# A change to a kernel

A Trainium2 kernel in Tile. Each change is traced through the code before it is run; then its result is given, and at the end why.

## The inputs

From the reference program:

~~~python
D_MODEL = 2048
BATCH = 1
SEQ = 256
DEPTH = 1
S5_WIDTH = D_MODEL // 2
S5_GROUP = 16
S5_GROUPS = S5_WIDTH // S5_GROUP
S5_STATE = 64
S5_DT_MIN = 0.001
S5_DT_MAX = 0.1
DN_HEADS = 8
DN_DK = 128
DN_DV = 128
DN_QK_WIDTH = DN_HEADS * DN_DK
DN_V_WIDTH = DN_HEADS * DN_DV
DN_CONV = 4
DN_CHUNK = 64
DN_DT_MIN = 0.001
DN_DT_MAX = 0.1
FFN_DIM = 5632
FFN_CONV = 3
NORM_EPS = 1e-6
OFF_U = S5_WIDTH
OFF_QKV = OFF_U + 2 * DN_QK_WIDTH + DN_V_WIDTH
OFF_Z = OFF_QKV + DN_V_WIDTH
OFF_BETA = OFF_Z + DN_HEADS
OFF_ALPHA = OFF_BETA + DN_HEADS
OFF_GS = OFF_ALPHA + D_MODEL
N_IN = OFF_GS + D_MODEL
SPLITS = [OFF_U, OFF_QKV, OFF_Z, OFF_BETA, OFF_ALPHA, OFF_GS]
HEAD_DIM_A = 64
HQ_A = 16
HKV_A = 4
GQA_GROUP = HQ_A // HKV_A
WINDOW = 128
ROPE_THETA = 10000.0
H_B = 4
DK_B = D_MODEL // 2 // H_B
DV_B = D_MODEL // H_B
GK_RANK = 16
GK_NORMALIZER = 16.0
CHUNK = 64
D_FF = ((8 * D_MODEL // 3 + 255) // 256) * 256
CONV_WIDTH = 3
EPS = 1e-6
Q_A = HQ_A * HEAD_DIM_A
QK_B = H_B * DK_B
def setup_inputs(seed=0):
    out = dict(first_inputs(seed))
    for name, value in second_inputs(seed + 1).items():
        if name != "x":
            out[name + "_2"] = value
    return out
def setup_inputs(seed=0):
    import zlib
    import numpy as np
    out = dict(_drawn_inputs(seed))
    spreads = {}
    factors = {'mix_norm_w': 3.919,
     's5_log_dt': 35.352,
     's5_a_re': 64.0,
     's5_a_im': 35.064,
     's5_b_re': 48.536,
     's5_b_im': 50.488,
     's5_c_re': 49.088,
     's5_c_im': 49.408,
     'dn_norm_w': 7.907,
     'ffn_norm_w': 3.538,
     'mix_norm_pre_2': 5.133,
     'mix_norm_post_2': 8.0,
     'attn_sinks_2': 64.0,
     'b_gk_2': 4.35,
     'gla_norm_2': 8.0,
     'ffn_norm_pre_2': 21.259,
     'ffn_norm_post_2': 34.486,
     'conv_b_2': 21.312}
    for name, (base, spread) in spreads.items():
        noise = np.random.default_rng([zlib.crc32(name.encode()), seed]).standard_normal(out[name].shape)
        drawn = base * np.exp(spread * noise) if base else spread * noise
        out[name] = jnp.asarray(drawn.astype(out[name].dtype))
    for name, factor in factors.items():
        out[name] = (out[name] * factor).astype(out[name].dtype)
    return out
~~~

## The kernel

This version passes the check below. Parts that the changes do not touch are left out, as marked.

~~~python
import numpy as np
import concourse.bass as bass
import concourse.tile as tile
from concourse import mybir
F32 = mybir.dt.float32
F32R = mybir.dt.float32r
I32 = mybir.dt.int32
A = mybir.AluOpType
AF = mybir.ActivationFunctionType
PSUM = bass.MemoryType.PSUM
DRAM = bass.MemoryType.DRAM
P = 128
L = 256
DM = 2048
KT = DM // P
EPS = 1e-6
NEG = -1.0e30
MAGIC = 12582912.0
PI2 = float(np.float32(6.2831849))
HALF_FF = 22
class Job:
    def __init__(self, name, kt, groups, form="F", k0=0):
        self.name, self.kt, self.groups, self.form, self.k0 = name, kt, groups, form, k0
def _pair(base, n):
    return [[base + 2 * i, base + 2 * i + 1] for i in range(n // 2)]
# ... lines 26 to 59 left out
SOURCE = {
# ... lines 61 to 73 left out
JOB_SRC = {j: s for s, js in SOURCE.items() for j in js}
def chunk_list(job):
    out = []
    for gi, g in enumerate(job.groups):
        step = 8 if len(g) == 2 else 16
        for k in range(0, job.kt, step):
            out.append((gi, k, min(step, job.kt - k)))
    return out
def pack_offsets():
    off, sizes = {}, {}
    for j in job_list():
        src = JOB_SRC[j.name]
        at = sizes.get(src, 0)
        for gi, k, nk in chunk_list(j):
            off[j.name, gi, k] = at
            at += P * nk * P * len(j.groups[gi])
        sizes[src] = at
    return off, sizes
QA_HEADS = [0, 4, 1, 5, 2, 6, 3, 7, 8, 12, 9, 13, 10, 14, 11, 15]
def tile_columns(src, w):
    if src == "w_in":
        pad = np.zeros((w.shape[0], P), w.dtype)
        pad[:, 0:8] = w[:, 5120:5128]
        pad[:, 32:40] = w[:, 5128:5136]
        return [w[:, :1024], pad, w[:, 1024:5120], w[:, 5136:]]
    if src == "w_in_2":
        pad = np.zeros((w.shape[0], P), w.dtype)
        pad[:, :16] = w[:, 5632:5648]
        qa = w[:, :1024].reshape(-1, 16, 64)[:, QA_HEADS].reshape(-1, 1024)
        return [qa, w[:, 1024:5632], pad, w[:, 5648:]]
    return [w]
# ... lines 105 to 125 left out
def cols(v):
    return np.ascontiguousarray(v.reshape(-1, P).T)
def taps(w):
    k, c = w.shape
    return w.reshape(k, c // P, P).transpose(2, 1, 0).reshape(P, -1)
def rows8(v):
    out = np.zeros((P, 1), v.dtype)
    out[:8, 0] = v
    return out
PV = [
# ... lines 136 to 139 left out
PV_OFF = {}
# ... lines 141 to 144 left out
PV_N = _n
def s5_state(v):
    return np.ascontiguousarray(v.reshape(32, P).T)
def s5_blocks(v):
    out = np.zeros((2, 64, 32, 2, 16), v.dtype)
    v = v.reshape(32, 2, 64, 16)
    for e in range(2):
        out[e, :, :, e, :] = v[:, e].transpose(1, 0, 2)
    return out.reshape(P, 1024)
def constants():
# ... lines 155 to 161 left out
    c0 = np.concatenate([c["ident"], c["ones"], z], 1)
    tri = np.where(i[:, None] <= i[None, :], 0.0, NEG)
    a = [tri, np.zeros((P, P))]
    for n in (16, 32, 64):
        bi, bj = i[:, None] // n, i[None, :] // n
        a.append(-((bi == bj + 1) & (bi % 2 == 1)).astype(np.float32))
    a.append(np.broadcast_to(2 * np.arange(P), (P, P)))
    ca = np.concatenate(a, 1).astype(np.float32)
    q, kk = i[:, None], i[None, :]
    m = [np.where(kk > q, 0.0, NEG), np.where(kk <= q, 0.0, NEG)]
    m.append(((q // 64 == kk // 64) & (q <= kk)).astype(np.float32))
# ... lines 173 to 180 left out
    inv = np.float32(10000.0) ** (-np.arange(0, 64, 2, dtype=np.float32) / np.float32(64))
    m.append(inv[i % 32][:, None])
    cb = np.concatenate(m, 1).astype(np.float32)
    return c0, ca, cb
C0_N = 272
CA_N = 768
CB_N = 769
def pieces(v, n):
    out = []
    for _ in range(n):
        m, e = np.frexp(v)
        p = float(np.ldexp(np.trunc(m * 4096), e - 12))
        out.append(p)
        v -= p
    return out, float(v)
class StopBuild(Exception):
    pass
class Kern:
    def __init__(self, tc, ap, taps=None, stop=None):
        self.tc, self.ap, self.nc = tc, ap, tc.nc
        self.taps, self.stop = taps or {}, stop
        self.V, self.S, self.G, self.T = self.nc.vector, self.nc.scalar, self.nc.gpsimd, self.nc.tensor
        self.off, _ = pack_offsets()
        self.jobs = {j.name: j for j in job_list()}
        self.bg = []
        self.rate = {}
        self.fg = []
        self.forced = {}
        self.pool_lo = 0
    def tt(self, out, a, b, op, eng=None):
        (eng or self.V).tensor_tensor(out=out, in0=a, in1=b, op=op)
    def ts(self, out, a, s1, op0, s2=None, op1=None, eng=None):
        kw = {} if op1 is None else dict(op1=op1)
        (eng or self.V).tensor_scalar(out=out, in0=a, scalar1=s1, scalar2=s2, op0=op0, **kw)
    def stt(self, out, a, s, b, op0, op1):
        self.V.scalar_tensor_tensor(out=out, in0=a, scalar=s, in1=b, op0=op0, op1=op1)
    def act(self, out, a, f, scale=1.0, bias=0.0, accum=None):
        kw = {} if accum is None else dict(accum_out=accum)
        self.S.activation(out, a, f, bias=bias, scale=scale, **kw)
    def dma(self, out, a):
        self.nc.sync.dma_start(out, a)
    def tap(self, name, t):
        if name in self.taps:
            self.dma(self.taps[name], t)
    def sbt(self, shape, dt=F32, tag=None, bufs=1, name=None):
        return self.sb.tile(shape, dt, tag=tag, bufs=bufs, name=name or tag)
    def bank(self, i):
        return self.banks[:, i]
    def pv(self, name, i=0, n=1):
        o, _ = PV_OFF[name]
        return self.pvt[:, o + i:o + i + n]
    def step(self):
        for lst in (self.fg, self.bg):
            for g in list(lst):
                try:
                    for _ in range(self.rate.get(id(g), 1)):
                        next(g)
                except StopIteration:
                    lst.remove(g)
    def finish(self, g, why):
        n = 0
        while g in self.bg or g in self.fg:
            self.step()
            n += 1
        if n:
            self.forced[why] = n
    def flush(self):
        while self.fg:
            for g in list(self.fg):
                try:
                    next(g)
                except StopIteration:
                    self.fg.remove(g)
    def spawn(self, g, rate=1):
        self.bg.append(g)
        self.rate[id(g)] = rate
        return g
    MOD_EVERY = {"up1a": 2, "dw1a": 3, "up1b": 2, "dw1b": 3, "qb": 2, "kb": 2, "vb": 2, "og": 2, "ga": 2, "gb": 2, "wba": 2, "wbb": 2}
    def plan(self, names):
# ... lines 260 to 262 left out
        for nm in names:
            j = self.jobs[nm]
            self.job_start[nm] = len(self.units)
            for ci, (gi, k, nk) in enumerate(chunk_list(j)):
                since += 1
                if (ci >= 4 or nm != "up1a") and mods < 96 and since >= self.MOD_EVERY.get(nm, 1 << 30):
                    self.units.append((len(self.chunks), None, 0, 0))
                    self.chunks.append((j, mods, None, 0, 0))
                    mods, since = mods + 1, 0
                nf = len(j.groups[gi])
# ... lines 273 to 279 left out
    def fetch(self, upto):
        while self.dma_at < min(upto, len(self.chunks)):
            j, gi, k, nk, nf = self.chunks[self.dma_at]
            n = nk * nf * P
            if k is None:
                t = self.sbt([P, DM], F32, "raw", self.RAWB, "raw")
                self.dma(t, self.ap["wmod"][gi * P:gi * P + P])
# ... lines 287 to 295 left out
    def split(self, upto):
        while self.split_at < min(upto, len(self.units)):
            u = self.split_at
            c, k, a, nk = self.units[u]
            self.fetch(c + self.RAWB)
            if k is None:
                r = self.raws[c]
                m = self.chunks[c][1]
# ... lines 304 to 317 left out
    def run(self, name, rhs, evac, ready=None):
        if name not in self.job_start:
            raise StopBuild
        j = self.jobs[name]
        u = self.job_start[name]
        T = self.T
        cur = None
        while u < len(self.units) and self.chunks[self.units[u][0]][0] is j:
            c, k, a, nk = self.units[u]
            if k is None:
                self.split(u + 1)
                u += 1
                continue
            _, gi, _, _, nf = self.chunks[c]
            self.split(u + self.HB - 1)
            if k == 0:
                cur = self.pmain.tile([P, 2, 512], F32, tag="main", bufs=2, name="main")
            hi, lo = self.his.pop(u), self.los.pop(u)
            w = nf * P
            st = 4 // nf
            for b in range(0, nk, st):
                if ready is not None:
                    while not ready(k + min(nk, b + st) - 1):
                        self.step()
                        self.forced[name] = self.forced.get(name, 0) + 1
                for kk in range(b, min(nk, b + st)):
                    x = rhs(k + kk)
                    first, last = k + kk == 0, k + kk == j.kt - 1
                    if j.form == "F":
                        for f in range(nf):
                            s = slice(kk * w + f * P, kk * w + f * P + P)
                            T.matmul(cur[:, f, :], hi[:, s], x, start=first, stop=False)
                            T.matmul(cur[:, f, 0:L], lo[:, s], x[:, 0:L], start=False, stop=last)
                    else:
                        s = slice(kk * w, kk * w + w)
                        for h in range(2):
                            xh, xl = x[:, h * P:h * P + P], x[:, L + h * P:L + h * P + P]
                            T.matmul(cur[:, h, :w], xh, hi[:, s], start=first, stop=False)
                            T.matmul(cur[:, h, :w], xh, lo[:, s], start=False, stop=False)
                            T.matmul(cur[:, h, :w], xl, hi[:, s], start=False, stop=last)
                self.step()
            u += 1
            if k + nk == j.kt:
                self.fg.append(evac(gi, cur))
    def halves(self, ps, nf=2, out=None):
        lo = self.sbt([P, 2, L], F32, "evlo", 1, "evlo")
        out = self.sbt([P, 2, L], F32, "ev", 3, "ev") if out is None else out
        self.S.copy(lo[:, :nf], ps[:, :nf, L:])
        self.tt(out[:, :nf], ps[:, :nf, :L], lo[:, :nf], A.add)
        return out
    def rsqrt(self, y, x, t):
        self.ts(t.bitcast(I32), x.bitcast(I32), 1, A.logical_shift_right)
        self.ts(y.bitcast(I32), t.bitcast(I32), -1.0, A.mult, 1597463007.0, A.add)
        self.ts(x, x, -0.5, A.mult)
        for _ in range(4):
            self.tt(t, y, y, A.mult)
            self.tt(t, t, x, A.mult)
            self.stt(y, t, 1.5, y, A.add, A.mult)
    def roundn(self, out, a, m=MAGIC, eng=None):
        self.ts(out, a, m, A.add, m, A.subtract, eng)
    def exp(self, out, x, n, t):
# ... lines 379 to 389 left out
        self.stt(out, t, 1.0, x, A.add, A.mult)
    def turns(self, th, tmp, hi=None):
        c, rest = pieces(1.0 / (2.0 * np.pi), 2)
        h, l, p, r, acc = tmp[:5]
# ... lines 394 to 396 left out
        self.stt(acc, th, rest, acc, A.mult, A.add)
        first = True
        for a, k in ((l, c[0]), (h, c[1]), (h, c[0])):
            self.ts(p, a, k, A.mult)
            self.roundn(r, p)
            self.tt(p, p, r, A.subtract)
            if hi is not None:
                self.roundn(r, p, 192.0)
                self.tt(p, p, r, A.subtract)
                if first:
                    self.ts(hi, r, 0.0, A.add)
                else:
                    self.tt(hi, hi, r, A.add)
                first = False
            self.tt(acc, acc, p, A.add)
            yield
        if hi is not None:
            self.roundn(r, hi)
            self.tt(hi, hi, r, A.subtract)
# ... lines 416 to 419 left out
    def token_rows(self, bank, col, acc, n=1):
        for h in range(2):
            self.T.matmul(bank[:, col + h:col + h + 1], acc[:, h * P:h * P + P], self.ones[:, 0:1], start=True, stop=True)
    def spread(self, bank, at, r, dg):
        for h in range(2):
            self.ts(dg[:, h], self.ident, r[:, h:h + 1], A.mult)
        for h in range(2):
            self.T.matmul(bank[:, at + h * P:at + h * P + P], self.ones, dg[:, h], start=True, stop=True)
    def build(self, ctx):
        tc, ap = self.tc, self.ap
        self.RAWB, self.HB = 3, 4
        self.sb = ctx.enter_context(tc.tile_pool(name="sb", bufs=1))
        self.pmain = ctx.enter_context(tc.tile_pool(name="pmain", bufs=2, space=PSUM))
        self.pbg = ctx.enter_context(tc.tile_pool(name="pbg", bufs=1, space=PSUM))
        self.banks = self.pbg.tile([P, 4, 512], F32, name="banks")
        self.dr = ctx.enter_context(tc.tile_pool(name="dr", bufs=1, space=DRAM))
# ... lines 436 to 454 left out
    def dram(self, name, shape):
        return self.dr.tile(shape, F32, tag=name, name=name, bufs=1)
    def xrhs(self, k):
        return self.xs[:, k, :]
    def square_into(self, acc, x, sq, first, scale=None):
        n = x.shape[1]
        G = self.G
        for i in range(n):
            if first and i == 0:
                self.tt(acc, x[:, i], x[:, i], A.mult, G)
            else:
                self.tt(sq[:, i], x[:, i], x[:, i], A.mult, G)
                self.tt(acc, acc, sq[:, i], A.add, G)
    def split_scaled(self, k, x, w):
        hi, lo = self.xs[:, k, 0:L], self.xs[:, k, L:]
        self.act(hi, x, AF.Copy, scale=w)
        self.stt(lo, x, w, hi.bitcast(F32), A.mult, A.subtract)
    def split_into(self, dst, x, scale=1.0):
        hi, lo = dst[:, 0:L], dst[:, L:]
        self.act(hi, x, AF.Copy, scale=scale)
        if scale == 1.0:
            self.tt(lo, x, hi.bitcast(F32), A.subtract)
        else:
            self.stt(lo, x, scale, hi.bitcast(F32), A.mult, A.subtract)
    def rms_rows(self, bank, acc):
        self.token_rows(bank, 0, acc)
        self.rms_finish(bank[:, 0:2], bank)
    def rms_finish(self, sums, bank):
        sm = self.sm
        self.ts(sm[:, 0:2], sums, 1.0 / DM, A.mult, EPS, A.add)
        self.rsqrt(sm[:, 2:4], sm[:, 0:2], sm[:, 4:6])
        dg = self.sbt([P, 2, P], F32, "dg")
        self.spread(bank, 256, sm[:, 2:4], dg)
        self.S.copy(self.R, bank[:, 256:512])
    def rbc(self, n):
        return self.R.unsqueeze(1).to_broadcast([P, n, L])
    def block1(self):
        ap = self.ap
        V, S, G, T = self.V, self.S, self.G, self.T
        self.big = self.sbt([P, 11264], F32, "big")
        self.X = self.sbt([P, 4096], F32, "X")
        self.ys32 = self.sbt([P, 4096], F32, "ysp")
        self.small = self.sbt([P, 2048], F32, "small")
        self.tmp = self.sbt([P, 3584], F32, "tmp")
        self.pc = self.sbt([P, CB_N], F32, "pc")
        x = self.big[:, 0:4096].rearrange("p (k t) -> p k t", t=L)
        self.dma(x[:, 0:2], ap["x"][:, 0:2])
        self.dma(x[:, 2:4], ap["x"][:, 2:4])
        self.fetch(1)
        self.dma(x[:, 4:8], ap["x"][:, 4:8])
        self.dma(x[:, 8:16], ap["x"][:, 8:16])
        self.c0_load()
        self.fetch(2)
        sq = self.tmp[:, 0:2048].rearrange("p (k t) -> p k t", t=L)
        bk = [self.bank(2), self.bank(3)]
        for k in range(KT):
            self.split_scaled(k, x[:, k], self.pv("mixw", k))
            s = sq[:, k % 8]
            self.tt(s, x[:, k], x[:, k], A.mult, G if k % 2 else None)
            for h in range(2):
                T.matmul(bk[h][:, 0:1], s[:, h * P:h * P + P], self.ones[:, 0:1], start=k == 0, stop=k == KT - 1)
        self.dma(self.pc[:, 0:CA_N], ap["ca"])
        self.rms_finish(self.banks[:, 2:4, 0], self.bank(1))
        self.u = self.X[:, 0:2048].rearrange("p (k t) -> p k t", t=L)
        self.z = self.X[:, 2048:4096].rearrange("p (k t) -> p k t", t=L)
        self.qkv = self.big[:, 0:6144].rearrange("p (k t) -> p k t", t=L)
        self.ba = self.sbt([P, L], F32, "dg", name="ba")
        self.d_gs = self.dram("d_gs", [8, P, 512])
        self.d_z = self.dram("d_z", [4, P, 512])
        self.d_gdn = self.dram("d_gdn", [8, P, 512])
        self.d_m1 = self.dram("d_m1", [16, P, L])
        self.u_done = 0
        s5 = self.spawn(self.s5_task())
        self.run("u", self.xrhs, self.ev_u)
        self.run("ba", self.xrhs, self.ev_ba)
        for i, nm in enumerate("qkv"):
            self.run(nm, self.xrhs, lambda g, ps, i=i: self.ev_qkv(8 * i + 2 * g, ps))
        self.run("z", self.xrhs, self.ev_z)
        self.run("gs", self.xrhs, lambda g, ps: self.ev_gate(self.d_gs, g, ps, 1.0))
        self.finish(s5, "s5")
        self.flush()
        ysp = self.sbt([P, 8, 512], F32R, "ysp", name="ysp")
        for k in range(8):
            y = self.u[:, k]
            self.act(y, y, AF.Gelu)
            self.split_into(ysp[:, k], y)
        if "y_s5" in self.taps:
            self.tap("y_s5", self.u)
        self.small = self.sbt([P, 2048], F32, "small")
        dn = self.spawn(self.dn_task(), 2)
        self.run("glu", lambda k: ysp[:, k], self.ev_glu)
        self.run("gdn", self.xrhs, lambda g, ps: self.ev_gate(self.d_gdn, g, ps, 2.0))
        self.finish(dn, "dn")
        self.flush()
        ydn = self.sbt([P, 8, 512], F32R, "ysp", name="ydn")
        for k in range(8):
            self.split_into(ydn[:, k], self.qkv[:, k])
        self.tap("y_dn", self.qkv[:, 0:8])
        self.merge_load(0)
        self.run("dnp", lambda k: ydn[:, k], self.ev_dnp)
        self.flush()
        x = self.X.rearrange("p (k t) -> p k t", t=L)
        for i in range(4):
            self.dma(x[:, 4 * i:4 * i + 4], ap["x"][:, 4 * i:4 * i + 4])
        self.x = x
        self.sc = self.sbt([P, DM], F32, "small", name="sc")
        self.dma(self.sc, bass.AP(ap["c"].tensor, 0, [[0, P], [1, DM]]))
        self.act(self.sc, self.sc, AF.Silu)
        self.run("wout", self.xrhs, self.ev_wout)
        self.flush()
        self.tap("x_mid", self.x)
        self.rms_rows(self.bank(3), self.acc[0])
        for k in range(KT):
            self.split_scaled(k, x[:, k], self.pv("ffnw", k))
        self.ffn("1")
    def ev_u(self, g, ps):
        raw = self.halves(ps)
        yield
        self.tt(self.u[:, 2 * g:2 * g + 2], raw, self.rbc(2), A.mult, self.G)
        self.u_done = g + 1
    def ev_ba(self, g, ps):
        raw = self.halves(ps, 1)
        yield
        self.tt(self.ba, raw[:, 0], self.R, A.mult, self.G)
    def ev_qkv(self, t, ps):
        raw = self.halves(ps)
        yield
        self.tt(raw, raw, self.rbc(2), A.mult, self.G)
        yield
        yield
        for i in range(2):
            self.act(self.qkv[:, t + i], raw[:, i], AF.Copy, scale=self.pv("dnconv", 4 * (t + i) + 3))
        yield
        for i in range(2):
            o = self.qkv[:, t + i]
            for s in (1, 2, 3):
                self.stt(o[:, s:], raw[:, i, :L - s], self.pv("dnconv", 4 * (t + i) + 3 - s), o[:, s:], A.mult, A.add)
            yield
        yield
        self.act(self.qkv[:, t:t + 2], self.qkv[:, t:t + 2], AF.Silu)
    def ev_z(self, g, ps):
        raw = self.halves(ps)
        yield
        self.tt(raw, raw, self.rbc(2), A.mult, self.G)
        yield
        yield
        self.act(raw, raw, AF.Silu)
        yield
        yield
        self.dma(self.d_z[g], raw)
    def ev_gate(self, dst, g, ps, c):
        raw = self.halves(ps)
        yield
        self.tt(raw, raw, self.rbc(2), A.mult, self.G)
        yield
        yield
        self.act(raw, raw, AF.Tanh, scale=0.5)
        yield
        self.ts(raw, raw, c, A.mult, c, A.add, self.G)
        yield
        yield
        self.dma(dst[g], raw)
    def ev_glu(self, f, ps):
        gl = self.tmp[:, 3072 + L * (f % 2):3072 + L * (f % 2) + L]
        self.dma(gl, self.d_gs[f // 2][:, L * (f % 2):L * (f % 2) + L])
        raw = self.halves(ps)
        yield
        self.act(raw[:, 1], raw[:, 1], AF.Tanh, scale=0.5)
        yield
        self.stt(raw[:, 0], raw[:, 1], 1.0, raw[:, 0], A.add, A.mult)
        yield
        self.tt(raw[:, 0], raw[:, 0], gl, A.mult, self.G)
        yield
        self.dma(self.d_m1[f], raw[:, 0])
    def merge_load(self, g):
        b = 1024 * (g % 2)
        t = self.tmp[:, b:b + 1024].rearrange("p (a k t) -> p a k t", a=2, t=L)
        self.dma(t[:, 0], self.d_gdn[g].rearrange("p (k t) -> p k t", t=L))
        self.dma(t[:, 1], self.d_m1[2 * g:2 * g + 2].rearrange("k p t -> p k t"))
        self.ml = getattr(self, "ml", {})
        self.ml[g] = t
    def ev_dnp(self, g, ps):
        if g < 7:
            self.merge_load(g + 1)
        t = self.ml.pop(g)
        raw = self.halves(ps)
        yield
        self.tt(raw, raw, t[:, 0], A.mult, self.G)
        yield
        self.tt(raw, raw, t[:, 1], A.add, self.G)
        yield
        yield
        for i in range(2):
            self.split_into(self.xs[:, 2 * g + i], raw[:, i], 0.25)
    def ev_wout(self, g, ps):
        raw = self.halves(ps)
        yield
        x = self.x[:, 2 * g:2 * g + 2]
        self.tt(x, x, raw, A.add)
        yield
        sq = self.tmp[:, 0:512].rearrange("p (k t) -> p k t", t=L)
        self.square_into(self.acc[0], x, sq, g == 0)
    def s5_task(self):
        ap, V, S, G, T = self.ap, self.V, self.S, self.G, self.T
        sp = self.small[:, 0:1280].rearrange("p (a n) -> p a n", n=32)
        c = [sp[:, i] for i in range(40)]
        tmp = self.tmp
# ... lines 662 to 680 left out
        self.tt(fl, li, dt, A.mult)
        yield from self.turns(fl, c[10:15], fh)
        e, k, sg, ph, p2, a = c[10:16]
        self.tt(e, fh, fl, A.add)
# ... lines 685 to 726 left out
        def b3(x):
            return x.rearrange("p (s n) -> p s n", n=32)
        def wcol(x):
            return x.unsqueeze(2).to_broadcast([P, 32, 32])
# ... lines 731 to 736 left out
        def cmul(o, o2, x, y, p, q, op, op2):
            self.tt(o, x, p, A.mult, G)
            self.tt(t3, y, q, A.mult)
            yield
            self.tt(o, o, t3, op, G)
            yield
            self.tt(o2, y, p, A.mult, G)
            self.tt(t3, x, q, A.mult)
            yield
            self.tt(o2, o2, t3, op2, G)
            yield
        yield from cmul(w0, w1, br, bi, crb, cib, A.subtract, A.add)
        yield from cmul(v0, v1, w0, w1, arb, aib, A.subtract, A.add)
        yield from cmul(c2, c3, c0, c1, arb, aib, A.add, A.subtract)
        mag2 = c[23]
        self.tt(mag2, mag, mag, A.mult)
# ... lines 753 to 770 left out
        def tables(j):
# ... lines 772 to 788 left out
            self.act(cs, r, AF.Sin, scale=-PI2, bias=half_pi)
        yield from tables(0)
        for j in range(8):
            while self.u_done <= j // 2:
                yield
            cs, sn = (cs0, sn0) if j % 2 == 0 else (cs1, sn1)
# ... lines 795 to 802 left out
                            T.matmul(o, bt[at:at + 32, j % 4, w], ue[at:at + 32, x], start=x == 0, stop=x == 1)
                yield
                pr, pi = self.banks[:, 0:2, 0:P], self.banks[:, 0:2, P:L]
                s = slice(2 * hf, 2 * hf + 2)
                for o, x, y in ((t1, pr, cs), (t2, pi, sn), (t3, pi, cs), (t4, pr, sn)):
                    self.tt(o[:, s], x, y[:, s], A.mult)
                yield
            self.tt(t1, t1, t2, A.add, G)
            self.tt(t3, t3, t4, A.subtract, G)
            yield
            if j < 7:
                nxt = tables(j + 1)
                next(nxt)
                yield
            for t in (t1, t3):
                for i in range(4):
                    m = mag2[:, 4 * j + i:4 * j + i + 1]
                    V.tensor_tensor_scan(t[:, i], m.to_broadcast([P, P]), t[:, i], 0.0, A.mult, A.add)
                yield
            if j < 7:
                next(nxt)
            self.tt(t2, t1, cs, A.mult)
            self.tt(t1, t1, sn, A.mult)
            yield
            self.stt(t4, t3, -1.0, sn, A.mult, A.mult)
            self.tt(t3, t3, cs, A.mult)
            yield
            yb = self.bank(2)
            terms = ((t2, 0), (t4, 0), (t1, 1), (t3, 1))
            for i in range(4):
                s = slice(32 * i, 32 * i + 32)
                T.matmul(yb[s, 0:P], direct[:, j, s], ue[:, 0], start=True, stop=False)
            for n, (t, w) in enumerate(terms):
                for i in range(4):
                    T.matmul(yb[32 * i:32 * i + 32, 1:P], cmat[:, 2 + w, 4 * j + i], t[:, i, 0:P - 1], start=False, stop=n == 3)
            for n, (t, w) in enumerate(terms):
                for i in range(4):
                    T.matmul(yb[32 * i:32 * i + 32, P:L], cmat[:, w, 4 * j + i], t[:, i], start=n == 0, stop=n == 3)
            if j < 7:
                for _ in nxt:
                    yield
            yield
            self.stt(ue, ue, self.pv("s5d", j), yb[:, 0:L].rearrange("p (e m) -> p e m", e=2), A.mult, A.add)
    def dn_task(self):
        V, S, G, T = self.V, self.S, self.G, self.T
        sm, tmp, big = self.small, self.tmp, self.big
        row = sm[0:8]
        beta, ax, tr, g0 = (row[:, L * i:L * i + L] for i in range(4))
        g1 = row[:, 1024:1152]
        rqk, bk = row[:, 1152:1664], row[:, 1664:1920]
        rq, rk = rqk[:, 0:L], rqk[:, L:]
        tokc = sm[:, 1920:1968].rearrange("p (a h) -> p a h", h=8)
        mask = self.pc[:, 0:256]
        lvl = [self.pc[:, 256 + P * i:384 + P * i] for i in range(3)]
        LT = big[:, 6144:7680].rearrange("p (h n) -> p h n", n=384)
        AT = big[:, 7680:9216].rearrange("p (h n) -> p h n", n=384)
        TD = big[:, 9216:10240].rearrange("p (h n) -> p h n", n=P)
        TT = big[:, 10240:11264].rearrange("p (h n) -> p h n", n=P)
        q, k, v = (self.qkv[:, 8 * i:8 * i + 8] for i in range(3))
        def sel(h):
            return self.ident[0:8, h:h + 1].to_broadcast([8, P])
        def pick(h):
            return self.pick[:, 7 - h:15 - h]
        for i in range(4):
            self.dma(self.z[:, 2 * i:2 * i + 2], self.d_z[i].rearrange("p (k t) -> p k t", t=L))
        self.act(beta, self.ba[0:8], AF.Tanh, scale=0.5)
        S.copy(ax, self.ba[32:40])
        yield
        self.ts(beta, beta, 0.5, A.mult, 0.5, A.add)
        self.ts(ax, ax, self.pv("dtb")[0:8], A.add)
        yield
        ea = sm[0:8, 1968:1969]
        self.act(tr, ax, AF.Abs)
        self.act(tr, tr, AF.Exp, scale=-1.0)
        self.act(ea, self.pv("alog")[0:8], AF.Exp)
        yield
        self.ts(tr, tr, 1.0, A.add)
        yield
        self.act(tr, tr, AF.Ln)
        yield
        self.stt(ax, ax, 0.0, tr, A.max, A.add)
        self.ts(ax, ax, ea, A.mult, -1.0, A.mult)
        one = self.ones[0:8, 0:1]
        V.tensor_tensor_scan(g0, one.to_broadcast([8, L]), ax, 0.0, A.mult, A.add)
        V.tensor_tensor_scan(g1, one.to_broadcast([8, P]), ax[:, P:], 0.0, A.mult, A.add)
        bs = self.bank(3)
        for i, x in enumerate((q, k)):
            for h in range(8):
                sq = tmp[:, L * (h % 2):L * (h % 2) + L]
                self.act(sq, x[:, h], AF.Square)
                yield
                T.matmul(bs[0:8, L * i:L * i + L], pick(h), sq, start=h == 0, stop=h == 7)
        yield
        x8, t8 = tmp[0:8, 512:1024], tmp[0:8, 1024:1536]
        self.ts(x8, bs[0:8, :], EPS, A.add)
        self.rsqrt(rqk, x8, t8)
        self.ts(rq, rq, float(P ** -0.5), A.mult)
        yield
        self.tt(bk, beta, rk, A.mult)
        yield
        bt = self.bank(2)
        for i, x in enumerate((rk[:, 0:P], rk[:, P:], g0[:, 0:P], g1, beta[:, 0:P], beta[:, P:])):
            T.transpose(bt[:, 8 * i:8 * i + 8], x, self.ident[0:8, 0:8])
        yield
        self.V.tensor_copy(tokc, bt[:, 0:48].rearrange("p (a h) -> p a h", h=8))
        d_lt = self.dram("d_lt", [P, 1536])
        d_t = self.dram("d_t", [64, 256])
        d_tt = self.dram("d_tt", [64, 256])
        ex = [tmp[:, 1536 + 384 * i:1920 + 384 * i] for i in range(2)]
        Lb, Tb, TTb, pr = (sm[0:64, L * i:L * i + L] for i in (4, 5, 6, 7))
# ... lines 913 to 916 left out
        def dview(t):
            return t if isinstance(t, bass.AP) else t[:]
        for B in range(2):
            for hb in range(4):
                h = 4 * B + hb
                R, Bb, Kb, Qb = (self.bank(i) for i in range(4))
                T.matmul(R[:, 0:L], sel(h), g0, start=True, stop=True)
                T.matmul(R[:, L:384], sel(h), g1, start=True, stop=True)
                T.matmul(Bb[:, 0:L], sel(h), bk, start=True, stop=True)
                T.matmul(Bb[:, L:], sel(h), rq, start=True, stop=True)
                for o, x in ((Kb, k), (Qb, q)):
                    T.matmul(o[:, 0:L], k[:, h, 0:P], x[:, h], start=True, stop=True)
                    T.matmul(o[:, L:384], k[:, h, P:], x[:, h, P:], start=True, stop=True)
                yield
                e = ex[hb % 2]
# ... lines 932 to 988 left out
            Y = [tmp[:, 0:512], tmp[:, 512:1024]]
            Y = [y.rearrange("p (h n) -> p h n", n=P) for y in Y]
            for li in range(3):
                by = [self.bank(0), self.bank(1)]
                for qd in range(2):
                    for i in range(4):
                        n = 4 * qd + i
                        T.matmul(by[qd][:, P * i:P * i + P], LT[:, n // 2, L * (n % 2):L * (n % 2) + P], TD[:, n], start=True, stop=True)
                yield
                bd = [None, None]
                for qd in range(2):
                    m = lvl[li].unsqueeze(1).to_broadcast([P, 4, P])
                    self.tt(Y[qd], by[qd].rearrange("p (h n) -> p h n", n=P), m, A.mult)
                    yield
                    bd[qd] = [self.bank(2 - 2 * qd), self.bank(3 - 2 * qd)]
                    for i in range(4):
                        n = 4 * qd + i
                        if li < 2:
                            T.matmul(bd[qd][0][:, P * i:P * i + P], TT[:, n], Y[qd][:, i], start=True, stop=True)
                        T.matmul(bd[qd][1][:, P * i:P * i + P], Y[qd][:, i], TT[:, n], start=True, stop=True)
                yield
                for qd in range(2):
                    for x, D in zip(bd[qd], (TD, TT)):
                        if D is TD and li == 2:
                            continue
                        d = D[:, 4 * qd:4 * qd + 4]
                        self.tt(d, d, x.rearrange("p (h n) -> p h n", n=P), A.add)
                        yield
            vb = v[:, 4 * B:4 * B + 4]
            vh = [vb[:, :, P * i:P * i + P] for i in range(2)]
            bx = self.bank(0)
            b4 = bx.rearrange("p (h n) -> p h n", n=P)
            for hb in range(4):
                T.matmul(b4[:, hb], TT[:, 2 * hb], vh[0][:, hb], start=True, stop=True)
            yield
            S.copy(vh[0], b4)
            yield
            bx = self.bank(1)
            b4 = bx.rearrange("p (h n) -> p h n", n=P)
            for hb in range(4):
                T.matmul(b4[:, hb], LT[:, hb, P:L], vh[0][:, hb], start=True, stop=True)
            yield
            self.tt(vh[1], vh[1], b4, A.subtract)
            yield
            bx = self.bank(0)
            b4 = bx.rearrange("p (h n) -> p h n", n=P)
            for hb in range(4):
                T.matmul(b4[:, hb], TT[:, 2 * hb + 1], vh[1][:, hb], start=True, stop=True)
            yield
            S.copy(vh[1], b4)
            yield
            bs = self.bank(3)
            for pr2 in range(2):
                bo = self.bank(1 + pr2).rearrange("p (h t) -> p h t", t=L)
                for i in range(2):
                    hb = 2 * pr2 + i
                    T.matmul(bo[:, i], vh[0][:, hb], AT[:, hb, 0:L], start=True, stop=False)
                    T.matmul(bo[:, i, P:], vh[1][:, hb], AT[:, hb, L:], start=False, stop=True)
                yield
                o = q[:, 4 * B + 2 * pr2:4 * B + 2 * pr2 + 2]
                sq = tmp[:, 512 * pr2:512 * pr2 + 512].rearrange("p (h t) -> p h t", t=L)
                self.act(sq, bo, AF.Square)
                S.copy(o, bo)
                yield
                for i in range(2):
                    hb = 2 * pr2 + i
                    T.matmul(bs[0:8, 0:L], pick(hb), sq[:, i], start=hb == 0, stop=hb == 3)
            yield
            x8, t8, r8 = tmp[0:8, 1024:1280], tmp[0:8, 1280:1536], row[:, 1152:1408] if B else ax
            r8 = ax
            self.ts(x8, bs[0:8, 0:L], 1.0 / P, A.mult, EPS, A.add)
            self.rsqrt(r8, x8, t8)
            yield
            yield
            for pr2 in range(2):
                br = self.bank(pr2).rearrange("p (h t) -> p h t", t=L)
                for i in range(2):
                    T.matmul(br[:, i], sel(2 * pr2 + i), r8, start=True, stop=True)
                yield
                a = 4 * B + 2 * pr2
                o = q[:, a:a + 2]
                self.stt(o, o, self.pv("dnnorm"), self.z[:, a:a + 2], A.mult, A.mult)
                yield
                self.tt(o, o, br, A.mult)
                yield
    def ffn(self, b):
        for h in "ab":
            act = self.sbt([P, HALF_FF, 512], F32R, "big", name="act" + b + h)
            done = set()
            self.run("up" + b + h, self.xrhs, lambda g, ps: self.ev_up(b, 22 * (h == "b") + g, g, act, done, ps))
            self.run("dw" + b + h, lambda k: act[:, k], lambda g, ps: self.ev_down(b + h, g, ps), lambda k: k in done)
        self.flush()
    def ev_up(self, b, f, i, act, done, ps):
        raw = self.halves(ps)
        yield
        if b == "1":
            self.tt(raw, raw, self.rbc(2), A.mult, self.G)
# ... lines 1086 to 1127 left out
    def shift_split(self, x, a, r, sh):
        for k in range(KT):
            t = self.tmp[:, L * (k % 4):L * (k % 4) + L]
            hi, lo = self.xs[:, k, 0:L], self.xs[:, k, L:]
            self.stt(t, x[:, k], a[:, k:k + 1], r, A.mult, A.mult)
            self.act(hi, t, AF.Identity, bias=sh[:, k:k + 1])
            self.stt(lo, t, sh[:, k:k + 1], hi.bitcast(F32), A.add, A.subtract)
    def modulation(self, i):
        assert self.mods >= 16 * i + 16, (self.mods, i)
        m = self.mod[:, 16 * i:16 * i + 16]
        self.tt(m, m, self.pv("bmod", 16 * i, 16), A.add)
        return m
    def block2(self):
        ap = self.ap
        V, S, G, T = self.V, self.S, self.G, self.T
# ... lines 1143 to 1166 left out
        def residual():
            for k in range(KT):
                self.stt(self.x[:, k], self.x[:, k], self.pv("finw", k), br[:, L:], A.mult, A.mult)
                if k % 4 == 3:
                    yield
            self.tap("x1", self.x)
            self.dma(d_x, self.X)
        self.fg.append(residual())
# ... lines 1175 to 1192 left out
        self.run("va", self.xrhs, lambda g, ps: self.ev_tokens(self.va, ps))
        self.flush()
        at = self.spawn(self.attention_task())
        self.run("gk", self.xrhs, self.ev_gk)
        self.run("qb", self.xrhs, lambda g, ps: self.ev_plain(self.qb[:, 2 * g:2 * g + 2], ps))
        self.run("kb", self.xrhs, lambda g, ps: self.ev_plain(self.kb[:, 2 * g:2 * g + 2], ps))
        self.run("vb", self.xrhs, lambda g, ps: self.ev_tokens(self.vb[:, :, L * g:L * g + L], ps))
        self.run("og", self.xrhs, self.ev_og)
        self.finish(at, "attention")
        gla = self.spawn(self.gla_task())
        self.run("ga", self.xrhs, lambda g, ps: self.ev_gate2(self.d_ga, g, ps))
        self.run("gb", self.xrhs, lambda g, ps: self.ev_gate2(self.d_gb, g, ps))
        self.flush()
        self.load(0, [self.d_ga])
        self.run("wba", lambda k: self.ya[:, k], self.ev_wba)
        self.finish(gla, "gla")
        self.flush()
        if "y_gla" in self.taps:
            y = self.taps["y_gla"].rearrange("p (k t) -> p k t", t=L)
            for k in range(KT):
                self.dma(y[:, k], self.ob(k))
# ... lines 1214 to 1216 left out
        self.run("wbb", self.xrhs, self.ev_wbb)
        self.flush()
        for k in range(KT):
            self.split_into(self.xs[:, k], self.x[:, k], 0.5)
        x1 = three(big[:, 0:4096])
        self.dma(big[:, 0:4096], d_x)
        self.run("wout2", self.xrhs, self.ev_wout2)
        self.flush()
        g1 = self.modulation(2)
        sh2, sc2 = self.modulation(3), self.modulation(4)
# ... lines 1227 to 1239 left out
        self.shift_split(x1, a2, self.R, sh2)
        self.tap("x2", big[:, 0:4096])
        self.dma(d_x, big[:, 0:4096])
        self.ffn("2")
# ... lines 1244 to 1249 left out
        for k in range(KT):
            self.stt(self.x[:, k], self.x[:, k], gw[:, k:k + 1], self.R, A.mult, A.mult)
            self.tt(x2[:, k], x2[:, k], self.x[:, k], A.add, G if k % 3 == 2 else None)
            if k % 4 == 3:
                self.dma(ap["out"][:, k - 3:k + 1], x2[:, k - 3:k + 1])
    def ob(self, k):
        h, t = divmod(k, 4)
        return (self.qb if t < 2 else self.kb)[:, 2 * h + t % 2]
    def ev_plain(self, out, ps):
        self.halves(ps, out=out)
        return
        yield
    def ev_tokens(self, out, ps):
        self.S.copy(out, ps[:, :, 0:L])
        return
        yield
    def ev_gk(self, g, ps):
        raw = self.halves(ps, 1)
        yield
        self.G.tensor_copy(self.gklr, raw[0:16, 0])
    def ev_og(self, g, ps):
        raw = self.halves(ps)
        yield
        t = self.tmp[:, 1536 + 512 * (g % 2):2048 + 512 * (g % 2)].rearrange("p (k t) -> p k t", t=L)
        self.act(t, raw, AF.Tanh, scale=0.5)
        yield
        self.stt(t, t, 1.0, raw, A.add, A.mult)
        yield
        self.dma(self.d_og[g], t)
    def ev_gate2(self, dst, g, ps):
        raw = self.halves(ps)
        yield
        self.act(raw, raw, AF.Tanh, scale=0.5)
        yield
        self.ts(raw, raw, 1.0, A.mult, 1.0, A.add, self.G)
        yield
        yield
        self.dma(dst[g], raw)
    def load(self, g, srcs):
        b = 1536 + 1024 * (g % 2)
        t = self.tmp[:, b:b + 512 * len(srcs)].rearrange("p (a k t) -> p a k t", a=len(srcs), t=L)
        for i, s in enumerate(srcs):
            self.dma(t[:, i], s[g].rearrange("p (k t) -> p k t", t=L))
        self.ml = getattr(self, "ml", {})
        self.ml[g] = t
    def ev_wba(self, g, ps):
        if g < 7:
            self.load(g + 1, [self.d_ga])
        t = self.ml.pop(g)
        raw = self.halves(ps)
        yield
        self.tt(raw, raw, t[:, 0], A.mult, self.G)
        yield
        yield
        self.dma(self.d_m2[g], raw)
    def ev_wbb(self, g, ps):
        if g < 7:
            self.load(g + 1, [self.d_gb, self.d_m2])
        t = self.ml.pop(g)
        raw = self.halves(ps)
        yield
        self.tt(raw, raw, t[:, 0], A.mult, self.G)
        yield
        self.tt(self.x[:, 2 * g:2 * g + 2], raw, t[:, 1], A.add, self.G)
    def ev_wout2(self, g, ps):
        x = self.x[:, 2 * g:2 * g + 2]
        self.halves(ps, out=x)
        yield
        sq = self.tmp[:, 0:512].rearrange("p (k t) -> p k t", t=L)
        self.square_into(self.acc[0], x, sq, g == 0)
    def attention_task(self):
        V, S, G, T = self.V, self.S, self.G, self.T
# ... lines 1322 to 1332 left out
        yield
        yield from self.turns(th, w)
        half_pi = self.sm[:, 10:11]
        V.memset(half_pi, float(np.pi / 2))
# ... lines 1337 to 1342 left out
        for x in [self.ka] + [self.qa[:, 2 * i:2 * i + 2] for i in range(4)]:
            bk = self.bank(0).rearrange("p (k t) -> p k t", t=L)
            for i in range(2):
                T.matmul(bk[:, i], swap, x[:, i], start=True, stop=True)
            yield
            self.tt(tt, bk, snb, A.mult)
# ... lines 1349 to 1352 left out
            yield
        self.tap("qa", X[:, 0:2048])
        sm = self.sbt([P, 24], F32, "asm")
        for t in range(8):
# ... lines 1357 to 1360 left out
            for e in range(2):
                s = slice(64 * e, 64 * e + 64)
                T.matmul(bs[e][:, 0:P], self.qa[s, t, 0:P], self.ka[s, kt, 0:P], start=True, stop=True)
                T.matmul(bs[e][:, P:384], self.qa[s, t, P:], self.ka[s, kt], start=True, stop=True)
            yield
            m, nm, den, es = (sm[:, 4 * i:4 * i + 4] for i in range(4))
# ... lines 1367 to 1395 left out
            for e in range(2):
                s = slice(64 * e, 64 * e + 64)
                v = slice(64 * (2 * kt + e), 64 * (2 * kt + e) + 64)
                T.matmul(bo[s, 0:L], self.va[:, 0, v], pt[e][:, 0:L], start=True, stop=False)
                T.matmul(bo[s, P:L], self.va[:, 1, v], pt[e][:, L:384], start=False, stop=True)
            yield
            self.split_into(self.ya[:, t], bo[:, 0:L])
            yield
    def gla_task(self):
        V, S, G, T = self.V, self.S, self.G, self.T
# ... lines 1406 to 1409 left out
        for i in range(4):
            bk = self.bank(i % 2).rearrange("p (k t) -> p k t", t=L)
            for n in range(2):
                t = 2 * i + n
                T.matmul(bk[:, n], self.wgk[:, P * t:P * t + P], self.gklr, start=True, stop=True)
            yield
            for n in range(2):
# ... lines 1417 to 1443 left out
        AT = [X[:, 2560 + 384 * i:2944 + 384 * i] for i in range(2)]
# ... lines 1445 to 1450 left out
        for h in range(4):
# ... lines 1452 to 1507 left out
            for t in range(4):
                o = bo[t // 2][:, L * (t % 2):L * (t % 2) + L]
                v = slice(512 * h + P * t, 512 * h + P * t + P)
                T.matmul(o, self.vb[:, 0, v], a[:, 0:L], start=True, stop=False)
                T.matmul(o[:, P:], self.vb[:, 1, v], a[:, L:], start=False, stop=True)
                if t % 2:
                    yield
# ... lines 1515 to 1534 left out
            for i in range(2):
                T.matmul(bn[:, L + P * i:L + P * i + P], self.ones, dg[:, i], start=True, stop=True)
            for i, o in enumerate((q, k)):
                for n in range(2):
# ... lines 1539 to 1544 left out
def arrays(inp):
# ... lines 1546 to 1550 left out
    vec = {
        "mixw": cols(g["mix_norm_w"][0]), "ffnw": cols(g["ffn_norm_w"][0]), "finw": cols(g["final_norm_w"]),
        "dnconv": taps(g["dn_conv_w"][0]), "dnnorm": cols(g["dn_norm_w"][0]), "conv1": taps(g["ffn_conv_w"][0]),
        "s5d": cols(g["s5_d"][0]), "alog": rows8(g["dn_a_log"][0]), "dtb": rows8(g["dn_dt_bias"][0]),
        "bmod": cols(g["b_mod_2"][0]), "mixpre": cols(g["mix_norm_pre_2"][0]), "mixpost": cols(g["mix_norm_post_2"][0]),
        "ffnpre": cols(g["ffn_norm_pre_2"][0]), "ffnpost": cols(g["ffn_norm_post_2"][0]),
        "bgk": cols(g["b_gk_2"][0]), "glan": cols(g["gla_norm_2"][0]), "conv2": taps(g["conv_w_2"][0]),
        "convb": cols(g["conv_b_2"][0]), "sinks": np.broadcast_to(g["attn_sinks_2"][0][QA_HEADS], (P, 16)),
    }
    out["pv"] = np.concatenate([vec[n] for n, _ in PV], 1)
    assert out["pv"].shape[1] == PV_N
    out["c0"], out["ca"], out["cb"] = constants()
    rep = np.broadcast_to(g["s5_log_dt"][0][:, None], (64, 64))
    out["s5p"] = np.concatenate([s5_state(rep), s5_state(g["s5_a_re"][0]), s5_state(g["s5_a_im"][0])], 1)
    out["s5b"] = np.concatenate([s5_blocks(g["s5_b_re"][0]), s5_blocks(g["s5_b_im"][0])], 1)
# ... lines 1566 to 1571 left out
def kernel(**inputs):
# ... lines 1573 to 1577 left out
    for name, a in arrays(inputs).items():
        feed["in_" + name] = a
        ap[name] = nc.dram_tensor("in_" + name, a.shape, mybir.dt.from_np(a.dtype), kind="ExternalInput").ap()
    ap["out"] = nc.dram_tensor("out_y", (P, KT, L), F32, kind="ExternalOutput").ap()
# ... lines 1582 to 1588 left out
~~~

## The check

Each version is built for the chip and then run in the instruction-level simulator with its race detector on. The run must end, and the outputs must be finite and agree with the reference within bounds. A version can fail by a data race, a semaphore race, a deadlock, NaN or inf, wrong values, a read of memory that it has not written, or a refusal by the build. The simulator fills memory that was never written with NaN and refuses most reads of bytes that still belong to an earlier tile. Tile gives a tile its slot at its first write; tiles of one tag take their slots in the order in which the code first writes them, while other ready work may be reordered; a deadlock over slots is found when the kernel is built.

## Change 1, to the kernel above

~~~diff
--- before.py
+++ after.py
@@ -524,27 +524,33 @@
         self.d_gdn = self.dram("d_gdn", [8, P, 512])
         self.d_m1 = self.dram("d_m1", [16, P, L])
         self.u_done = 0
-        s5 = self.spawn(self.s5_task())
+        s5, dn = self.s5_task(), None
+        def mixers():
+            yield from s5
+            self.s5_done = True
+            self.tap("y_s5", self.u)
+            while self.qkv_done < 12:
+                yield
+            yield from self.dn_task()
+        self.s5_done, self.qkv_done, self.z_done = False, 0, 0
+        mix = self.spawn(mixers(), 2)
         self.run("u", self.xrhs, self.ev_u)
         self.run("ba", self.xrhs, self.ev_ba)
         for i, nm in enumerate("qkv"):
             self.run(nm, self.xrhs, lambda g, ps, i=i: self.ev_qkv(8 * i + 2 * g, ps))
         self.run("z", self.xrhs, self.ev_z)
         self.run("gs", self.xrhs, lambda g, ps: self.ev_gate(self.d_gs, g, ps, 1.0))
-        self.finish(s5, "s5")
-        self.flush()
+        while not self.s5_done:
+            self.step()
+            self.forced["s5"] = self.forced.get("s5", 0) + 1
         ysp = self.sbt([P, 8, 512], F32R, "ysp", name="ysp")
         for k in range(8):
             y = self.u[:, k]
             self.act(y, y, AF.Gelu)
             self.split_into(ysp[:, k], y)
-        if "y_s5" in self.taps:
-            self.tap("y_s5", self.u)
-        self.small = self.sbt([P, 2048], F32, "small")
-        dn = self.spawn(self.dn_task(), 2)
         self.run("glu", lambda k: ysp[:, k], self.ev_glu)
         self.run("gdn", self.xrhs, lambda g, ps: self.ev_gate(self.d_gdn, g, ps, 2.0))
-        self.finish(dn, "dn")
+        self.finish(mix, "dn")
         self.flush()
         ydn = self.sbt([P, 8, 512], F32R, "ysp", name="ydn")
         for k in range(8):
@@ -592,6 +598,7 @@
             yield
         yield
         self.act(self.qkv[:, t:t + 2], self.qkv[:, t:t + 2], AF.Silu)
+        self.qkv_done += 1
     def ev_z(self, g, ps):
         raw = self.halves(ps)
         yield
@@ -602,6 +609,7 @@
         yield
         yield
         self.dma(self.d_z[g], raw)
+        self.z_done += 1
     def ev_gate(self, dst, g, ps, c):
         raw = self.halves(ps)
         yield
@@ -845,6 +853,7 @@
             self.stt(ue, ue, self.pv("s5d", j), yb[:, 0:L].rearrange("p (e m) -> p e m", e=2), A.mult, A.add)
     def dn_task(self):
         V, S, G, T = self.V, self.S, self.G, self.T
+        self.small = self.sbt([P, 2048], F32, "small")
         sm, tmp, big = self.small, self.tmp, self.big
         row = sm[0:8]
         beta, ax, tr, g0 = (row[:, L * i:L * i + L] for i in range(4))
@@ -863,8 +872,6 @@
             return self.ident[0:8, h:h + 1].to_broadcast([8, P])
         def pick(h):
             return self.pick[:, 7 - h:15 - h]
-        for i in range(4):
-            self.dma(self.z[:, 2 * i:2 * i + 2], self.d_z[i].rearrange("p (k t) -> p k t", t=L))
         self.act(beta, self.ba[0:8], AF.Tanh, scale=0.5)
         S.copy(ax, self.ba[32:40])
         yield
@@ -1037,6 +1044,11 @@
             yield
             S.copy(vh[1], b4)
             yield
+            if B == 0:
+                while self.z_done < 4:
+                    yield
+                for i in range(4):
+                    self.dma(self.z[:, 2 * i:2 * i + 2], self.d_z[i].rearrange("p (k t) -> p k t", t=L))
             bs = self.bank(3)
             for pr2 in range(2):
                 bo = self.bank(1 + pr2).rearrange("p (h t) -> p h t", t=L)
~~~

### Trace

**Step 1. Hunks in order.**
- block1, spawn: `s5_task` is wrapped in `mixers()`, which then waits for `qkv_done` and runs `dn_task`. The rate goes from 1 to 2. Three new attributes appear.
- block1, after `gs`: `finish(s5)` and `flush()` become a loop on `s5_done`. The separate `small` tile and the `dn` spawn go, and `finish(mix, "dn")` replaces `finish(dn, "dn")`.
- `ev_qkv` and `ev_z`: counters at their ends.
- `dn_task`: takes the `small` tile itself (tag `small`, one slot). The four `d_z` to `self.z` DMAs move from its head to B == 0, after `S.copy(vh[1], b4)`.

**Step 2. Do the names exist when read?** `s5` is a closure variable set before `mixers` is called. `self.s5_done, self.qkv_done, self.z_done = False, 0, 0` stands before `spawn`, and generators run lazily, so the first `next` comes in `run("u", ...)`. `mix` is kept in a local, so its `id` in `self.rate` cannot be reused by a foreground generator. The unused `dn = None` does no harm.

**Step 3. Can the Python waits spin for ever?** The qkv wait needs 12. The loop `for i, nm in enumerate("qkv")` uses index `8 * i + 2 * g`, so each job has four groups: 3 x 4 = 12 increments. z fills 8 tiles through `d_z` of shape [4, P, 512], giving four increments. `step` advances `fg` before `bg`, also inside `finish`, so pending evacuations reach their counters. In `while not self.s5_done`, s5 waits only on `u_done <= j // 2`, and at j = 7 that needs 4, reached when the fourth `ev_u` has run. Each loop ends.

**Step 4. s5 at rate 2.** Could it read `u` before it is written? For j = 0 the test `self.u_done <= 0` holds it until `ev_u(0)` has issued the multiply and set `u_done = 1`. For j = 5 it waits for 3. For j = 7 it waits for 4. The guard does not depend on rate. Partly omitted `s5_task` lines hide its exact scratch, but `x` in `big` was last read in the loop before the spawn, and running s5 earlier against q, k, v moves its accesses away from theirs.

**Step 5. dn's start against the tail of s5.** `mixers` enters `dn_task` in the same `next` as, or some later `next` than, s5's last instruction, never before. The new `small` tile gets its slot at its first write, the `act(beta, ...)`, and every use of the old one (`mag2` in the scans, for instance) stands earlier in the code. One slot is therefore released by earlier work only, so no cycle over slots. The original `self.small` object is what s5 took its views from. The later `sc` tile of tag `small` comes after `finish(mix)`.

**Step 6. dn's inputs at the earlier start.** `self.qkv` is complete in code order: `qkv_done += 1` follows the Silu. `self.ba` is written by `ev_ba`, whose job precedes q, k and v. Its generator is one yield long and was appended before q's first group, so it has finished many steps before 12 is reached. The printed lines show no other `dg` tile between. `mask` and `lvl` lie in `pc[:, 0:640]`, loaded with `ca` before the spawn. Tile orders the accesses themselves.

**Step 7. Scratch shared with foreground work that is now concurrent.** dn may overlap z and gs. `ev_z` and `ev_gate` touch only the `main` tile they evacuate, `ev`/`evlo` tiles, `R`, and DRAM. dn's printed areas include `tmp[:, 0:2304]`, `big[:, 6144:11264]`, `small`, `qkv`, `self.ba`, `self.z` and the four banks. The main matmuls write `pmain`, a separate PSUM pool. `ev_glu` uses `tmp[:, 3072:3584]`; it overlapped dn before as well, and s5's use of `tmp` has ended by code order. Omitted lines 913–916 and 932–988 cannot be checked here. The s5 and dn matmuls in banks 0 to 3 follow one another in one generator, so no dn accumulation chain is opened within an s5 chain.

**Step 8. The moved z load.** Who reads `self.z` first? `self.stt(o, o, self.pv("dnnorm"), self.z[:, a:a + 2], ...)` at the end of B == 0, a = 0 and 2. The four DMAs stand before it in the same trip and write z tiles 0 to 7. For B == 1, a = 4 and 6 read tiles 4 to 7, already loaded. Nothing between overwrites `X[:, 2048:4096]` in the printed lines. The DRAM side: `self.dma(self.d_z[g], raw)` comes before `z_done += 1`, so all four stores are in the code before the loads. The Trainium skill's DMA page warns that two DMAs are not ordered by sharing a queue and need the first's completion semaphore; `d_z` is a pool tile, and Tile tracks the read after write and emits that wait. No unordered DMA pair results.

**Step 9. The removed flush.** What did it guarantee? Up to one `ev_gate` of gs may still be in flight when `glu` begins. Does `ev_glu` then read an unwritten `d_gs`? `ev_glu(0)` reads `d_gs[0]`, stored seven groups earlier. The last store, `d_gs[7]`, needs six yields after its append. A glu group has eight k tiles with two files each, st = 2, hence four steps; `d_gs[7]` is first read at f = 14, more than fifty steps later. The write is traced first.

**Step 10. `ev` slots without the flush.** There are three slots. The last gs tile lives about seven steps from its append. glu group 0 takes its tile from the fifth step, group 1 from the ninth. `ev_glu` itself spans five `next` calls, so two consecutive glu tiles overlap at most briefly. At any time at most two or three are live, so no new tile's first write precedes the last use of the tile whose slot it needs. `evlo` is used inside `halves` only.

**Step 11. ysp.** Its first write follows `s5_done`, hence all s5 readings of `ys32`, which has the same tag. `act(y, y, AF.Gelu)` reads the `u` s5 finished. dn does not touch `X[:, 0:2048]` in printed lines. `ydn` comes after the glu matmuls and `finish(mix)`, when `qkv[:, 0:8]` is final; `merge_load(0)` writes `tmp` after that too, and the flush before it leaves `d_gdn` and `d_m1` stored.

**Step 12. Weighing.** No fault was met. No new kind of operand appears: the moved DMAs are DRAM to SBUF as before. The arithmetic is the same in another interleaving. The riskiest new access is the late read of `self.z`, closed by `while self.z_done < 4: yield` ahead of the loads and by the loads' place before the first `stt`. What remains is the omitted part of dn and s5. The version is expected to pass.

Verdict before the run: it passes the check (chance of passing: 86 in 100).

### Result

The version passed the check.

## Why change 1 passed

A near version produced NaN or inf:

~~~text
NonfiniteError: d_z_197 has 65536 nan elements, 100%
~~~

From that version to this one:

~~~diff
--- before.py
+++ after.py
@@ -533,5 +533,5 @@
                 yield
             yield from self.dn_task()
-        self.s5_done, self.qkv_done = False, 0
+        self.s5_done, self.qkv_done, self.z_done = False, 0, 0
         mix = self.spawn(mixers(), 2)
         self.run("u", self.xrhs, self.ev_u)
@@ -610,4 +610,5 @@
         yield
         self.dma(self.d_z[g], raw)
+        self.z_done += 1
     def ev_gate(self, dst, g, ps, c):
         raw = self.halves(ps)
@@ -872,6 +873,4 @@
         def pick(h):
             return self.pick[:, 7 - h:15 - h]
-        for i in range(4):
-            self.dma(self.z[:, 2 * i:2 * i + 2], self.d_z[i].rearrange("p (k t) -> p k t", t=L))
         self.act(beta, self.ba[0:8], AF.Tanh, scale=0.5)
         S.copy(ax, self.ba[32:40])
@@ -1046,4 +1045,9 @@
             S.copy(vh[1], b4)
             yield
+            if B == 0:
+                while self.z_done < 4:
+                    yield
+                for i in range(4):
+                    self.dma(self.z[:, 2 * i:2 * i + 2], self.d_z[i].rearrange("p (k t) -> p k t", t=L))
             bs = self.bank(3)
             for pr2 in range(2):
~~~

The dangerous place is the load of `self.z`. `dn_task` now starts as soon as s5 has ended and `qkv_done` is 12, with the z job possibly unfinished. `ev_z` issues `self.dma(self.d_z[g], raw)` only at its sixth `next`, so a load issued from the head of `dn_task` can stand in the code before the store that fills the DRAM. Tile orders a read after writes already traced; it cannot order it after a write traced later.

The near version did that, and its message fits: `d_z_197 has 65536 nan elements, 100%`. One slab `[P, 512]` is 128 x 512 = 65536, so a whole `d_z` slab was read unwritten. Which slab is not stated.

This version counts each traced store with `self.z_done += 1`, holds the loads behind `while self.z_done < 4: yield`, and places them before the first `self.stt(o, o, self.pv("dnnorm"), self.z[:, a:a + 2], ...)`. In the passing kernel `finish(s5)` and `flush()` stood after the z job and before the dn spawn, so every store was traced first. The deciding rule, that a read's writer must be traced before it, comes from the code and the message, not from a skill page.

The trace in hindsight. The forecast was right. Step 8 decided it: four `d_z` stores precede `z_done` reaching 4, and the loads precede the first `stt` on `self.z`. No step that bears on the verdict proves false; Step 2 says too much of `id`, since the local `mix` keeps it from reuse only until `block1` returns, while the entry stays in `self.rate`. Recounted: 12 `ev_qkv` groups, four z stores, six yields in `ev_gate`, five `next` calls in `ev_glu`, and 15 x 4 = 60 steps before `d_gs[7]` is read, so "more than fifty" holds. Steps 4, 5 and 7 rested partly on left-out s5 and dn lines; the pass settles those for the simulator. The chip was not run.

To carry over. When a background task is started earlier and a flush before it is removed, find for each DRAM tile it loads the store that fills it, and check that the code order, a counter or a wait makes that store traced first.
